# A change to a kernel

A Trainium2 kernel in raw Bass. Each change is traced through the code before it is run; then its result is given, and at the end why.

## The inputs

From the reference program:

~~~python
D_MODEL = 1024
BATCH = 1
SEQ = 512
DEPTH = 2
GRID_W = 64
CTX_LEN = 256
N_MIXERS = 2
N_A_LAYERS = (DEPTH + 1) // 2
N_B_LAYERS = DEPTH // 2
CHUNK = 64
EPS = 1e-6
N_MOD = 6
A_HEADS = 8
A_DK = D_MODEL // 16
A_DV = D_MODEL // 8
A_PROJ = 2 * A_HEADS * A_DK + 2 * A_HEADS * A_DV + 4 * A_HEADS
CONV_W = 5
B_HEADS = 8
B_DK = D_MODEL // B_HEADS
B_DV = D_MODEL // B_HEADS
B_PROJ = 2 * B_HEADS * B_DK + 2 * B_HEADS * B_DV
ROPE_BASE = 10000.0
N_EXPERTS = 16
EXPERT_FF = D_MODEL
CAPACITY_FACTOR = 2
DEPTH_2 = 1
MIX_WIDTH = D_MODEL
DA_HEADS = 4
DA_QK_DIM = 64
DA_V_DIM = 2 * DA_QK_DIM
DA_WIDTH = DA_HEADS * DA_V_DIM
GLA_HEADS = 4
GLA_V_DIM = 64
GLA_K_DIM = GLA_V_DIM // 2
GLA_WIDTH = GLA_HEADS * GLA_V_DIM
GLA_GATE_RANK = 16
GLA_GATE_NORM = 16.0
GLA_CHUNK = 64
POOL_WINDOWS = (2, 4, 8, 16)
POOL_GROUPS = 4
POOL_WIDTH = MIX_WIDTH - DA_WIDTH - GLA_WIDTH
POOL_GROUP_DIM = POOL_WIDTH // POOL_GROUPS
DA_Q_COLS = DA_HEADS * 2 * DA_QK_DIM
DA_V_COLS = DA_WIDTH
def setup_inputs(seed=0):
    out = dict(first_inputs(seed))
    for name, value in second_inputs(seed + 1).items():
        if name != "x":
            out[name + "_2"] = value
    return out
def setup_inputs(seed=0):
    import zlib
    import numpy as np
    out = dict(_drawn_inputs(seed))
    spreads = {}
    factors = {'norm_mix_g': 4.553,
     'norm_ffn_g': 4.888,
     'mlstm_conv_b': 8.0,
     'mlstm_igate_b': 8.0,
     'mlstm_head_norm_g': 5.833,
     'ret_group_norm_g': 8.0,
     'lambda_vecs_2': 5.166,
     'gla_gate_b_2': 5.596}
    for name, (base, spread) in spreads.items():
        noise = np.random.default_rng([zlib.crc32(name.encode()), seed]).standard_normal(out[name].shape)
        drawn = base * np.exp(spread * noise) if base else spread * noise
        out[name] = jnp.asarray(drawn.astype(out[name].dtype))
    for name, factor in factors.items():
        out[name] = (out[name] * factor).astype(out[name].dtype)
    return out
~~~

## The kernel

This version passes the check below. Parts that the changes do not touch are left out, as marked.

~~~python
from contextlib import ExitStack
import numpy as np
import concourse.bass as bass
from concourse import mybir
F32 = mybir.dt.float32
U32 = mybir.dt.uint32
ACT = mybir.ActivationFunctionType
ALU = mybir.AluOpType
AX_X = mybir.AxisListType.X
P = 128
D = 1024
KT = D // P
LAT, CTX = 512, 256
TOK = LAT + CTX
LT, CT = LAT // P, CTX // P
TT = LT + CT
# ... lines 17 to 19 left out
HEADS = 8
A_DK, DV = 64, 128
# ... lines 22 to 65 left out
    def __init__(self, eng, sem, at=0):
        self.eng, self.sem, self.at = eng, sem, at
# ... lines 68 to 83 left out
        self.ones = sb("ones", [P, P])
    def col(self, name, n=0):
        return self.vec[:, VEC_AT[name] + n, :]
    def cols(self, name, n):
        at = VEC_AT[name]
        return self.vec[:, at:at + n, 0]
def square_sums(ctx, nc, K, name, parts, ready, sq=None, pairs=False):
    if sq is None:
        sq = ctx.enter_context(nc.sbuf_tensor(f"{name}_sq", [P, 2, TOK], F32))
    def squares(act, sig, c=None):
# ... lines 94 to 104 left out
        step = Steps(pool, sig["sq_summed"])
# ... lines 106 to 116 left out
        self.first = [0]
# ... lines 118 to 121 left out
        self.sig = Signals(nc, name)
        self.landed = [self.sig[f"landed_{s}"] for s in range(self.SLOTS)]
        self.at = 0
# ... lines 125 to 133 left out
    def fill(self, sp, free, limit=None):
# ... lines 135 to 148 left out
class Modulations:
    def __init__(self, nc, ctx, K, dram, sig, name, parts):
        sb = lambda n, s: ctx.enter_context(nc.sbuf_tensor(f"{name}_{n}", s, F32))
        pb = lambda n, s: ctx.enter_context(nc.psum_tensor(f"{name}_{n}", s, F32))
        self.K, self.dram, self.sig, self.parts = K, dram, sig, parts
        self.w = sb("ada_w", [P, KT, D])
        self.row = sb("ada_row", [P, D // 4])
        self.ps, self.ps_t = pb("ada_ps", [P, 512]), pb("ada_pst", [P, 512])
    def products(self, pe, n, landed):
        sig = self.sig
# ... lines 159 to 173 left out
        sig, K = self.sig, self.K
# ... lines 175 to 177 left out
        at = VEC_AT["ada_b"] + layer * 48 + part * KT
        bias = K.vec[:, at:at + KT, 0].rearrange("p (c b) -> p c b", b=2)
# ... lines 180 to 193 left out
    def __init__(self, nc, ctx, K, dram, sig, name, parts, room=None, blocks=None):
        sb = lambda n, s: ctx.enter_context(nc.sbuf_tensor(f"{name}_{n}", s, F32))
        self.K, self.dram, self.sig, self.parts = K, dram, sig, parts
        self.w = (sb("ada_w", [P, 2, D])[:] if room is None else room).rearrange("p q (c n) -> p q c n", c=4) \
            if blocks is None else blocks
        self.row = sb("ada_row", [P, D // 4])
        self.bank = bank = ctx.enter_context(nc.psum_tensor(f"{name}_ada_ps", [P, 512], F32))
# ... lines 201 to 208 left out
        sig = self.sig
# ... lines 210 to 219 left out
    def turn(self, pe, n):
        pe.wait_ge(self.sig["ada_row"], n + 1)
        for b in range(2):
            mm = pe.transpose(self.ps_t[:, b * P:(b + 1) * P], self.row[:, b * P:(b + 1) * P], self.K.ident[:])
        mm.then_inc(self.sig["ada_turned"], 1)
# ... lines 225 to 230 left out
        self.K, self.dram, self.sig, self.rooms = K, dram, Signals(nc, "late"), (sixth, last)
# ... lines 232 to 238 left out
        self.row, self.ps, self.ps_t = row, bank[:, 0:256], bank[:, 256:512]
    def tensor(self, pe):
        sig = self.sig
# ... lines 242 to 254 left out
        dve.tensor_copy(self.row[:], self.ps).then_inc(self.sig["row"], 1)
    def finish(self, dve):
        K = self.K
        dve.wait_ge(self.sig["turned"], 1)
        turned = self.ps_t.rearrange("p (b c r) -> p c b r", b=2, c=4)
        bias = K.cols("ada_b", KT).rearrange("p (c b) -> p c b", b=2)
# ... lines 261 to 263 left out
def first_stage(nc, K, dram, prefetch):
    sig = Signals(nc, "first")
    with ExitStack() as ctx:
# ... lines 267 to 269 left out
        root = K.total[:, 0:TT, 0]
        halves = ((0, KT // 2), (KT // 2, KT))
        with nc.Block() as block:
# ... lines 273 to 300 left out
            def _(pe):
                pe.wait_ge(sig["ones"], 1)
                for k in range(KT):
                    pe.wait_ge(sig["squared"], k + 1)
                    rows = slice(32 * (k % 4), 32 * (k % 4) + 32)
                    for a, b in BOTH:
                        mm = pe.matmul(ps_q[rows, a:b], K.ones[:, 0:32], K.h[:, k, a:b], start=(k < 4), stop=(k >= 4),
                                       skip_group_check=True)
# ... lines 309 to 324 left out
def dense(nc, K, dram, name, feed, rhs, segments, evacuate, by_token=0, engine="vector", beside=None, limit=None, between=None):
# ... lines 326 to 328 left out
    sig = Signals(nc, name)
# ... lines 330 to 401 left out
def seven(nc, K, dram, name, feed, rhs, sums, evacuate, make=True, by_token=False, mods=(), room=None, on_scalar=None,
# ... lines 403 to 408 left out
    per = half // P if by_token else 1
    items = [(g, t) for g in range(groups) for t in range(per)]
    N = width if by_token else half
    sig = Signals(nc, name)
# ... lines 413 to 428 left out
    with ExitStack() as ctx:
        S = ctx.enter_context(nc.sbuf_tensor(f"{name}_s", [P, 2, 3, hk, width], F32))
        keep = ctx.enter_context(nc.sbuf_tensor(f"{name}_keep", [P, 4, N], F32))
        first, fifth, U, V = (keep[:, n] for n in range(4))
        ps = ctx.enter_context(nc.psum_tensor(f"{name}_ps", [P, 7, 512], F32))
        side = SideModulations(nc, ctx, K, dram, sig, name, mods, room) if mods else None
        bank = lambda c, n: ps[:, 6 if n == 3 else 3 * (c % 2) + n, 0:N]
# ... lines 436 to 439 left out
        with nc.Block() as block:
# ... lines 441 to 460 left out
            def _(pe):
# ... lines 462 to 465 left out
                for c, (g, t) in enumerate(items):
# ... lines 467 to 470 left out
                    for at, p in enumerate(order(c)):
# ... lines 472 to 503 left out
                        for k in range(hk):
# ... lines 505 to 507 left out
                            mm = pe.matmul(bank(c, b), lhs, mov, start=(begin and k == 0), stop=(k == hk - 1),
                                           skip_group_check=True)
# ... lines 510 to 607 left out
def silu_behind(out, width):
    def first(act, n, a, b, psum):
# ... lines 610 to 622 left out
class Norm:
    def __init__(self, K, segments, gain, shift, given=False, late=None):
        self.K, self.segments, self.gain, self.shift, self.given, self.late = K, segments, gain, shift, given, late
        self.tiles = segments[-1][1] // P
    def begin(self, nc, ctx, sig, name, ps, columns):
        self.sig, self.ps, self.columns = sig, ps, columns
        sb = lambda n, s: ctx.enter_context(nc.sbuf_tensor(f"{name}_{n}", s, F32))
        self.root = sb("norm_root", [P, TT])
# ... lines 631 to 634 left out
        K, sig = self.K, self.sig
# ... lines 636 to 645 left out
    def scalar(self, act, meanwhile=None):
        K, sig = self.K, self.sig
        if not self.given:
            act.wait_ge(sig["norm_summed"], 1)
            act.activation(self.root[:, 0:self.tiles], self.columns[:, 0:self.tiles], ACT.Sqrt, bias=K.col("eps"),
                           scale=1.0 / D).then_inc(sig["norm_root"], 1)
# ... lines 652 to 661 left out
    def vector(self, dve):
        K, sig, n = self.K, self.sig, self.tiles
        inverse = K.total[:, 0:n, 0]
        if not self.given:
            inverse = self.root[:, 0:n]
# ... lines 667 to 681 left out
class DoubleNorm:
    def __init__(self, K, once):
        self.K, self.once = K, once
    def begin(self, nc, ctx, sig, name, ps, columns):
        self.sig, self.ps = sig, ps
# ... lines 687 to 696 left out
    def scalar(self, act):
        K, sig = self.K, self.sig
        act.wait_ge(sig["norm_mean"], 1)
        act.activation(self.s[:], self.mean[:], ACT.Sqrt, bias=K.col("eps"), scale=1.0 / D).then_inc(sig["norm_root"], 1)
        act.wait_ge(sig["norm_spread"], 2)
        act.activation(self.once[:], self.ps[:, LAT:2 * LAT], ACT.Copy).then_inc(sig["once"], 1)
    def vector(self, dve):
        K, sig = self.K, self.sig
        step = Steps(dve, sig["norm_dve"])
        r = K.total[:, 0:LT, 0]
        spread = lambda col: (K.ident[:].unsqueeze(1).to_broadcast([P, LT, P]), col.unsqueeze(2).to_broadcast([P, LT, P]))
# ... lines 708 to 713 left out
        dve.tensor_tensor(self.diag[:, 0], *spread(self.s[:]), ALU.mult).then_inc(sig["norm_diag"], 1)
        dve.tensor_tensor(self.diag[:, 1], *spread(r), ALU.mult).then_inc(sig["norm_diag"], 1)
        dve.wait_ge(sig["norm_spread"], 1)
        for k in range(KT):
            dve.scalar_tensor_tensor(K.h[:, k, 0:LAT], K.x[:, k, 0:LAT], self.gains[:, k, :], self.ps[:, 0:LAT],
                                     ALU.mult, ALU.mult).then_inc(sig["normed"], 1)
        dve.wait_ge(sig["once"], 1)
def modulated_norm(K, layer, part, segments, given=False, late=None):
# ... lines 722 to 724 left out
    squares, sums = square_sums(ctx, nc, K, name, [(k, 0, width) for k in range(KT)],
                                lambda eng, sig, u: eng.wait_ge(sig["c12" if u % 2 == 0 else "c21"], u // 2 + 1), pairs=True)
    return {"scalar": squares, "gpsimd": sums}
def add_gated(K, layer, part):
    def evacuate(dve, step, n, a, b, psum, extra):
        cuts = [a] + [LAT] * (a < LAT < b) + [b]
        for a0, b0 in zip(cuts, cuts[1:]):
            gate = K.mod[:, layer, int(a0 >= LAT), (3 * part + 2) * KT + n, :]
# ... lines 733 to 738 left out
def log_sigmoid_on_vector(dve, steps, sig, key, z, y, s, t, out, scale=1.0):
    steps(dve.scalar_tensor_tensor(y, z, -1.0, z, ALU.mult, ALU.max))
    dve.sem_inc(sig[key + "_abs"], 1)
# ... lines 742 to 752 left out
def log_sigmoid_on_scalar(act, sig, key, y):
    act.wait_ge(sig[key + "_abs"], 1)
    act.activation(y, y, ACT.Exp, scale=-1.0).then_inc(sig[key + "_exp"], 1)
def route(nc, K, dram, layer, nt, streams, router, router_landed, ids, norm, prefetch):
    name = f"route{layer}"
    T = nt * P
    sig = Signals(nc, name)
    with ExitStack() as ctx:
# ... lines 761 to 773 left out
        table = sb("table", [P, 1])
        pb = lambda n, s: ctx.enter_context(nc.psum_tensor(f"{name}_{n}", s, F32))
# ... lines 776 to 884 left out
def experts_stage(nc, K, dram, layer, segments):
    nt = LT if len(segments) == 1 else TT
    both = nt == TT
# ... lines 888 to 904 left out
    with ExitStack() as ctx:
# ... lines 906 to 911 left out
        sig = Signals(nc, name)
# ... lines 913 to 923 left out
        with ExitStack() as sub:
            sbs = lambda n, s: sub.enter_context(nc.sbuf_tensor(f"{name}_{n}", s, F32))
# ... lines 926 to 933 left out
            sq = ring[:, 0:2].rearrange("p s m d -> p (s m d)").rearrange("p (n t) -> p n t", t=LAT)
            table = sbs("table", [P, 1])
# ... lines 936 to 966 left out
            with nc.Block() as block:
# ... lines 968 to 996 left out
                def _(pe):
                    def add_alone(e, batch):
# ... lines 999 to 1001 left out
                        if both:
                            for u in batch:
                                r, dt = units[u]
                                t0, t1, _, _ = streams[r]
                                for tt in range(t0, t1):
                                    pe.matmul(ps[:, room(u), (tt - t0) * P:(tt - t0 + 1) * P],
                                              acc_tok[:, tt, dt * P:(dt + 1) * P], K.ident[:], start=(tt == t0), stop=False,
                                              skip_group_check=True)
# ... lines 1010 to 1022 left out
                    def add_last(batch):
                        for u in batch:
                            if u >= BANKS:
                                pe.wait_ge(sig["summed"], u - BANKS + 1)
                        spread_result(batch, last_y, LAST % 2, bank, True, "turned")
                    def token_sums(batch):
                        for u in batch:
                            r, dt = units[u]
                            t0, t1, _, _ = streams[r]
                            pe.wait_ge(sig["squared"], u + 1)
                            for q in range(t1 - t0):
                                mm = pe.matmul(ps[32 * q:32 * q + 32, 7, r * P:(r + 1) * P], weigh[:, dt],
                                               sq[:, u % 8, q * P:(q + 1) * P], start=(u == 0), stop=(dt == KT - 1),
                                               skip_group_check=True)
# ... lines 1037 to 1084 left out
                def _(act):
                    def gate(e):
                        act.wait_ge(sig["w_used"], used_up(e, GATE))
                        if e >= 1:
                            act.wait_ge(sig["hid"], e)
                        ins = act.activation(silu[:, 0:2].rearrange("p g c -> p (g c)"), lat_ps(GATE), ACT.Silu)
                        if both:
                            ins = act.activation(silu[:, 2], ctx_ps(GATE), ACT.Silu)
                        ins.then_inc(sig["silu"], 1)
# ... lines 1094 to 1106 left out
                    for u, (r, dt) in enumerate(units):
                        t0, t1, _, _ = streams[r]
                        act.wait_ge(sig["summed"], u + 1)
                        if u >= 8:
                            act.wait_ge(sig["sq_summed"], u - 7)
                        act.activation(sq[:, u % 8, 0:span(u)], K.x[:, dt, t0 * P:t1 * P], ACT.Square).then_inc(sig["squared"], 1)
# ... lines 1113 to 1120 left out
                    act.activation(K.total[:, 0:nt, 0], sums_by_token[:, :, 0], ACT.Sqrt, bias=K.col("eps"),
                                   scale=1.0 / D).then_inc(sig["root"], 1)
                @block.vector
                def _(dve):
# ... lines 1125 to 1198 left out
                    for u in range(len(units)):
# ... lines 1200 to 1202 left out
                        add(u, bank(u)).then_inc(sig["summed"], 1)
                    dve.wait_ge(sig["root"], 1)
# ... lines 1205 to 1214 left out
def mlstm_gates(nc, ctx, K, dram, w, landed, gate_rows, gate_tok, v, chunks):
# ... lines 1216 to 1233 left out
    def turn(pe, sig):
        pe.wait_ge(sig["m_exp"], 1)
        for n, u, rows in ((0, 0, gate_rows[:, 0]), (0, 1, gate_rows[:, 2]), (1, 0, weights[:, 1])):
            for tt in range(TT):
                mm = pe.transpose(turned[n][:, u * TT + tt], rows[:, tt * P:(tt + 1) * P], K.ident[0:R, 0:R])
        mm.then_inc(sig["turned"], 1)
# ... lines 1240 to 1246 left out
    def chain(dve, sig):
        step = Steps(dve, sig["dve"])
# ... lines 1249 to 1253 left out
        for kind, (t, bias) in enumerate(((ig, "ig_b"), (fg, "fg_b"))):
# ... lines 1255 to 1281 left out
        dve.sem_inc(sig["rows"], 1)
# ... lines 1283 to 1319 left out
    sig = chunks["sig"]
# ... lines 1321 to 1325 left out
def mlstm_attention(nc, K, dram, qk, v, o, gate_room, gate_tok, room, chunks):
    sig, E, W, decay = (chunks[n] for n in ("sig", "E", "W", "decay"))
# ... lines 1328 to 1331 left out
    with ExitStack() as ctx:
# ... lines 1333 to 1338 left out
        pb = lambda n, s: ctx.enter_context(nc.psum_tensor(f"mlstm_{n}", s, F32))
        ps_s, ps_o, ps_u = pb("pss", [P, 1024]), pb("pso", [P, 4, 512]), pb("psu", [P, 2, 512])
# ... lines 1341 to 1352 left out
        with nc.Block() as block:
# ... lines 1354 to 1370 left out
            def _(pe):
# ... lines 1372 to 1403 left out
                def outs(h, q):
# ... lines 1405 to 1407 left out
                    if n >= 2:
                        pe.wait_ge(sig["normed"], n - 1)
# ... lines 1410 to 1417 left out
                    for b in range(2):
                        t = 2 * q + b
                        for d in range(2):
                            if place[d][t]:
                                mm = pe.matmul(out(n)[:, b, d], W[p % 2][half(h), d, tile(t)],
                                               state[half(h), p % 2, d, place[d][t] - 1], start=False, stop=True,
                                               skip_group_check=True)
# ... lines 1425 to 1450 left out
            def _(act):
                def exps(h, d, tiles):
                    act.wait_ge(sig["masked"], h + 1)
                    for t in tiles:
                        ins = act.activation(E[:, h % 4, d, tile(t)], E[:, h % 4, d, tile(t)], ACT.Exp,
                                             bias=gate_tok[:, t, 32 * d + h:32 * d + h + 1])
                    if d == 1 and t == TT - 1:
                        ins.then_inc(sig["exped"], 1)
                def first(h, q):
# ... lines 1460 to 1463 left out
                    ins.then_inc(sig["first"], 1)
                def squares(h, tiles):
                    act.wait_ge(sig["normed"], unit(h, 3))
                    for t in tiles:
                        if h:
                            act.wait_ge(sig["squared"], TT * (h - 1) + t + 1)
                        act.activation(K.sumsq[:, tile(t)], y[:, h, t], ACT.Square, accum_out=ss[:, h, t:t + 1]
                                       ).then_inc(sig["squared"], 1)
                def root(p):
                    act.wait_ge(sig["squared"], TT * (2 * p + 2))
                    act.activation(ss[:, 2 * p:2 * p + 2], ss[:, 2 * p:2 * p + 2], ACT.Sqrt, bias=K.col("eps"),
                                   scale=1.0 / DV).then_inc(sig["root"], 1)
# ... lines 1476 to 1500 left out
            def _(dve):
                step = Steps(dve, sig["dve"])
                def weigh(h):
# ... lines 1504 to 1510 left out
                    dve.sem_inc(sig["used"], 1)
                def scale_k(p):
# ... lines 1513 to 1521 left out
                    dve.sem_inc(sig["used"], 1)
# ... lines 1523 to 1544 left out
                def invert(h, q):
# ... lines 1546 to 1551 left out
                    dve.reciprocal(rv, rv).then_inc(sig["r"], 1)
                def second(h, q):
                    n = unit(h, q)
                    dve.wait_ge(sig["r"], n + 1)
                    dve.wait_ge(sig["first"], n + 1)
# ... lines 1557 to 1559 left out
                    ins.then_inc(sig["normed"], 1)
                def scale_y(h):
                    if h % 2 == 0:
                        dve.wait_ge(sig["root"], h // 2 + 1)
                        dve.reciprocal(ss[:, h:h + 2], ss[:, h:h + 2]).then_inc(sig["inverted"], 1)
# ... lines 1565 to 1567 left out
                def gate(h):
                    dve.wait_ge(sig["filled"], turn_of[f"y{h}"] + 1)
                    dve.scalar_tensor_tensor(o[:, h], ps_s[:, 0:TOK], K.col("head_norm_g", h), o[:, h], ALU.mult,
                                             ALU.mult).then_inc(sig["used"], 1)
# ... lines 1572 to 1610 left out
def mlstm_layer(nc, K, dram):
    with ExitStack() as ctx:
# ... lines 1613 to 1624 left out
        with ExitStack() as sub:
            sbs = lambda n, s: sub.enter_context(nc.sbuf_tensor(f"mlstm_{n}", s, F32))
# ... lines 1627 to 1629 left out
            def evacuate_o(act, sig, n, ps, done):
                act.activation(o[:, n], ps[:, 0:TOK], ACT.Sigmoid).then_inc(done, 1)
# ... lines 1632 to 1638 left out
        halves = four_sums((K.h[:].rearrange("p k t -> p (k t)"), 4, TOK // 2))
        seven(nc, K, dram, "mout", feed, o, halves, add_gated(K, 0, 0), mods=[(1, 0), (1, 1)],
              beside=sums_beside(ctx, nc, K, "mout", TOK))
        feed.release()
def mlstm_projections(nc, K, dram, feed, qk, v, o, gate_room, gate_w, gate_w_landed):
    with ExitStack() as ctx:
# ... lines 1645 to 1651 left out
        with ExitStack() as early:
            CTX_AT, WIDE = LAT + 4, TOK + 2
            halves = four_sums((o[:].rearrange("p k t -> p (k t)"), 4, TOK // 2))
# ... lines 1655 to 1690 left out
            def silu(act, sig, c, before=1):
                if c >= before:
                    act.wait_ge(sig["conv"], PER_PAIR * (c + 1 - before))
                    for n in (2 * c - 2, 2 * c - 1):
                        act.activation(qk[:, n, 0:TOK], qk[:, n, 0:TOK], ACT.Silu, bias=K.col("conv_b", n))
# ... lines 1696 to 1705 left out
            def evacuate_v(dve, step, tt, c, psum, extra):
                by_head = lambda t: None if t is None else t.rearrange("p (h c) -> p h c", h=2)
                return plus(dve, v[:, tt, 2 * c:2 * c + 2, 0:DV], by_head(psum), by_head(extra))
# ... lines 1709 to 1713 left out
class Rope:
    def __init__(self, nc, ctx, dram, v):
        sb = lambda n, s: ctx.enter_context(nc.sbuf_tensor(f"rope_{n}", s, F32))
        self.dram = dram
# ... lines 1718 to 1725 left out
    def turn(self, dve, sig, x, u):
        step = Steps(dve, sig["rope"], 3 * u)
        wide = lambda t: t[:].unsqueeze(1).to_broadcast([P, 4, LAT])
        xv = x[:, 4 * u:4 * u + 4, 0:LAT]
        dve.wait_ge(sig[f"swapped_{u}"], 64)
        step(dve.tensor_tensor(self.swapped[:, u], self.swapped[:, u], wide(self.sin), ALU.mult))
        step(dve.tensor_tensor(xv, xv, wide(self.cos), ALU.mult))
        step(dve.tensor_tensor(xv, xv, self.swapped[:, u], ALU.add))
# ... lines 1734 to 1739 left out
    def turn_k(self, k):
        def work(dve, sig, c):
            if c in (1, 2):
                dve.wait_ge(sig["rope_tables"], 32)
                self.turn(dve, sig, k, c - 1)
        return work
    def load_q(self, q):
        def work(pool, sig):
            self.swap(pool, sig, q)
            pool.wait_ge(sig["means"], 1)
            for tt in range(TT):
                pool.tensor_tensor(self.by_head[:, tt], self.by_head[:, tt],
                                   self.mean[:, tt].unsqueeze(2).to_broadcast([P, HEADS, DV]), ALU.subtract)
        return work
    def turn_q(self, q):
        def work(dve, sig, c):
            if c == 0:
                dve.tensor_reduce(self.mean[:], self.by_head, AX_X, ALU.add).then_inc(sig["added"], 1)
                dve.wait_ge(sig["added"], 1)
                dve.tensor_scalar(self.mean[:], self.mean[:], 1.0 / DV, None, ALU.mult).then_inc(sig["means"], 1)
            elif c < 3:
                self.turn(dve, sig, q, c - 1)
        return work
def retention_layer(nc, K, dram):
    SCALE = DV ** -0.5
    NL, NC = 7 * P, 5 * P
    with ExitStack() as ctx:
# ... lines 1767 to 1769 left out
        k = sb("k", [P, HEADS, TOK])
# ... lines 1771 to 1774 left out
        halves = four_sums((flat(q), 2, TOK // 2), (flat(g), 2, TOK // 2))
# ... lines 1776 to 1781 left out
        with ExitStack() as sub:
            rope = Rope(nc, sub, dram, v)
            seven(nc, K, dram, "rq", feed, latents, tails(K), add_into(q), after=rope.turn_k(k),
                  beside={"gpsimd": rope.load_k(k)})
            first, others = silu_behind(g, LAT)
            seven(nc, K, dram, "rg", feed, latents, tails(K), add_into(g), make=False, on_scalar=first, after=rope.turn_q(q),
                  beside={"gpsimd": rope.load_q(q), "scalar": others}, limit=feed.first[4] + 2)
        sig = Signals(nc, "ret")
        with ExitStack() as sub:
            sbs = lambda n, s: sub.enter_context(nc.sbuf_tensor(f"reta_{n}", s, F32))
            idle = feed.slots[:, 2:4].rearrange("p s n -> p (s n)")
            tables, at = [], 0
            for width in (NL, NL, NL, NC, NC):
                tables.append(idle[:, at:at + width])
                at += width
            later, sooner, once, ctx_f, ctx_b = tables
            logg, la, lb, lc = (sbs(n, [P, 16]) for n in ("logg", "la", "lb", "lc"))
# ... lines 1799 to 1805 stand in the diff
            side = SideModulations(nc, sub, K, dram, sig, "ret", [(1, 2), (1, 3), (1, 4), (1, 5)],
                                   blocks=K.x[:, :, LAT:TOK].rearrange("p (q c) n -> p q c n", q=2))
            with nc.Block() as block:
                @block.sync
# ... lines 1810 to 1815 stand in the diff
                def _(pe):
                    def mix(h):
                        pe.wait_ge(sig["weighted"], TT * (h + 1))
                        if h >= 2:
                            pe.wait_ge(sig["copied"], h - 1)
                        for j in range(TT):
# ... lines 1822 to 1837 stand in the diff
                                pe.wait_ge(sig["weighted"], u - 3)
# ... lines 1839 to 1851 stand in the diff
                    act.wait_ge(sig["tables"], 80)
# ... lines 1853 to 1866 stand in the diff
                        act.activation(lat_w[:], later, ACT.Copy, scale=logg[:, h:h + 1]).then_inc(sig["lat_later"], 1)
                        act.wait_ge(sig["lat_log"], h + 1)
                        act.activation(lat_w[:], lat_w[:], ACT.Exp).then_inc(sig["lat_exp"], 1)
# ... lines 1870 to 1882 stand in the diff
                    log_sigmoid_on_vector(dve, step, sig, "g", K.cols("decay_logit", 16), la[:], lb[:], lc[:], logg[:])
                    dve.sem_inc(sig["logg"], 1)
                    dve.wait_ge(sig["tables"], 80)
                    def gate(h):
                        dve.wait_ge(sig["squared"], h + 1)
                        step(dve.scalar_tensor_tensor(y[:, h], ps_y[:, h % 2], K.col("ret_gn_g", h), g[:, h], ALU.mult,
# ... lines 1889 to 1898 stand in the diff
                                                      ALU.mult, ALU.add))
                        dve.sem_inc(sig["lat_log"], 1)
                        dve.wait_ge(sig["lat_exp"], h + 1)
                        step(dve.tensor_tensor(lat_w[:], lat_w[:], once, ALU.mult))
                        dve.wait_ge(sig["ctx_exp"], h + 1)
                        step(dve.tensor_tensor(ctx_w[:], ctx_w[:], ctx_x[:], ALU.add))
                        if h >= 2:
                            dve.wait_ge(sig["mixed"], h - 1)
                        for j in range(TT):
                            dve.wait_ge(sig["scores"], h * TT + j + 1)
                            w = lat_w[:, (3 - j) * P:(3 - j) * P + LAT] if j < LT else ctx_w[:, (5 - j) * P:(5 - j) * P + LAT]
                            dve.scalar_tensor_tensor(prob[:, h % 2, j], ps_s[:, (h * TT + j) % 4], SCALE, w, ALU.mult,
                                                     ALU.mult).then_inc(sig["weighted"], 1)
# ... lines 1912 to 1927 stand in the diff
        feed.release()
def hybrid_tables(nc, ctx, dram, mixed):
    sb = lambda n, s: ctx.enter_context(nc.sbuf_tensor(f"hyt_{n}", s, F32))
    NB = 5 * P
    T = {"w_lr": sb("w_lr", [P, KT, 32]), "gla_gate_w": sb("gate_w", [P, P]), "keep": sb("keep", [P, LAT]),
         "causal": sb("causal", [P, P]), "heads": sb("heads", [P, GLA_HEADS * GLA_DV]), "reverse": sb("reverse", [P, P]),
         "spread": sb("spread", [P, 4, 32]), "back": sb("back", [P, 3, P]), "rel_bias": sb("rel", [32, DA_HEADS])}
    T["pool_w"] = sb("pool_w", [P, 2, P])
    flat = mixed[:].rearrange("p k t -> p (k t)")
    T["bucket"], T["never"], T["by_dist"] = flat[0:32, 0:NB], flat[0:DA_HEADS, NB:2 * NB], flat[0:DA_HEADS, 2 * NB:3 * NB]
    T["slanted"] = mixed[:, 4:8]
    def load(pool, sig):
        for n in ("w_lr", "bucket", "rel_bias", "never", "gla_gate_w", "spread", "back", "reverse", "keep", "causal", "heads"):
            dst = T[n] if n in ("bucket", "never") else T[n][:]
            pool.dma_start(dst, dram[n]).then_inc(sig["tables"], 16)
        pool.memset(T["pool_w"][:], 0.0).then_inc(sig["pool_clear"], 1)
        pool.wait_ge(sig["pool_clear"], 1)
        for g in range(4):
            rows = slice(64 * (g % 2), 64 * (g % 2) + 64)
# ... lines 1947 to 1950 left out
def hybrid_mixers(nc, K, dram, feed, f, v, mixed, T, sig):
    H, C, PAD = DA_HEADS, GLA_CHUNK, 16
# ... lines 1953 to 1955 left out
    with ExitStack() as ctx:
        sb = lambda n, s: ctx.enter_context(nc.sbuf_tensor(f"hym_{n}", s, F32))
        bias = sb("bias", [P, H, LAT])
        s, wt, diag = sb("s", [P, 3, 2, LAT]), sb("wt", [P, 2, LT, P]), sb("diag", [P, 2, 2, P])
        top, total, inverse = sb("top", [P, 2, 2]), sb("total", [P, 2, 2]), sb("inverse", [P, 2, 2])
        lam, lam2, prod, minus = sb("lam", [P, 2]), sb("lam2", [P, 1]), sb("prod", [P, 2, DA_QK]), sb("minus", [P, P])
        gain, rq, root = sb("gain", [P, 1]), sb("rq", [P, 4 * H, 2]), sb("root", [P, LAT])
# ... lines 1963 to 1971 left out
        share = K.h[:, 0:4, LAT:TOK]
        halves = lambda t: t.rearrange("p (a n) -> p a n", a=2)
        head_sq = lambda h: K.x[:, 2 * h:2 * h + 2, LAT:TOK]
        gla_sq = (to_end, b)
        qk_sq = lambda u: s[:, u // 2, u % 2] if u < 6 else bias[:, u - 6]
        by_chunk = lambda t: t[:].rearrange("p (n c) -> p n c", c=C)
        group = lambda h: slice(32 * h, 32 * h + 32)
        with nc.Block() as block:
            @block.sync
            def _(sp):
# ... lines 1982 to 1988 left out
                for c in range(3):
                    if feed.asked < feed.first[-1]:
# ... lines 1991 to 1993 left out
            def _(pe):
# ... lines 1995 to 2005 left out
                def spread_k(h):
                    if h >= 2:
                        pe.wait_ge(sig["k_scaled"], h - 1)
                    pe.matmul(ps[:, 2 + h % 2], T["back"][group(h), 2], root[group(h)], start=True,
                              stop=True).then_inc(sig["k_spread"], 1)
                def reverse_bias(h):
                    pe.wait_ge(sig[f"slanted_{h}"], 16)
                    if h >= 2:
                        pe.wait_ge(sig["bias"], h - 1)
                    pe.matmul(ps[:, 4 + h % 2], T["reverse"][:], T["slanted"][:, h], start=True,
                              stop=True).then_inc(sig["reversed"], 1)
                def scores(u):
# ... lines 2018 to 2020 left out
                    for m in range(2):
                        rows = slice(DA_QK * m, DA_QK * (m + 1))
                        pe.matmul(ps[:, 2 + 2 * (u % 2) + m, 0:(i + 1) * P], f[rows, h, i * P:(i + 1) * P],
                                  f[rows, H + h, 0:(i + 1) * P], start=True, stop=True).then_inc(sig["scores"], 1)
                def turn(u):
                    h, i = units[u]
                    pe.wait_ge(sig["diag"], 2 * (u + 1))
                    if u >= 1:
                        pe.wait_ge(sig["turned_out"], u)
                    for j in range(i + 1):
                        for m in range(2):
                            mm = pe.matmul(ps[:, 6, j * P:(j + 1) * P], s[:, u % 3, m, j * P:(j + 1) * P], diag[:, u % 2, m],
                                           start=(m == 0), stop=(m == 1))
                    mm.then_inc(sig["turned"], 1)
                def mix(u):
                    h, i = units[u]
                    pe.wait_ge(sig["turned_out"], u + 1)
                    pe.wait_ge(sig["v"], LT * (h // 2 + 1))
                    if u % LT == 0 and h >= 1:
                        pe.wait_ge(sig["out"], h)
                    to = ps[:, 7, i * P:(i + 1) * P] if u < NUM - 1 else ps[:, 2, 0:P]
                    for j in range(i + 1):
                        mm = pe.matmul(to, v[:, j, h * P:(h + 1) * P], wt[:, u % 2, j], start=(j == 0), stop=(j == i))
                    mm.then_inc(sig["mixed"], 1)
# ... lines 2045 to 2050 left out
                def linear_scores(h):
# ... lines 2052 to 2055 left out
                    rows = slice(GLA_DK * h, GLA_DK * (h + 1))
# ... lines 2057 to 2060 left out
                def outer(n):
# ... lines 2062 to 2065 left out
                    rows = slice(C * (n % 2), C * (n % 2 + 1))
# ... lines 2067 to 2075 left out
                def linear_mix(pair):
# ... lines 2077 to 2079 left out
                    for t in range(LT):
                        for n in (2 * t, 2 * t + 1):
                            pe.matmul(to[:, n * C:(n + 1) * C], state(n)[:, pair * P:(pair + 1) * P],
                                      q_dec[:, n * C:(n + 1) * C], start=(n % 2 == 0), stop=False, skip_group_check=True)
                        for h in (2 * pair, 2 * pair + 1):
                            rows = slice(GLA_DV * (h % 2), GLA_DV * (h % 2 + 1))
                            mm = pe.matmul(to[rows, t * P:(t + 1) * P], v[:, t, H * P + h * GLA_DV:H * P + (h + 1) * GLA_DV],
                                           att[:, h, t * P:(t + 1) * P], start=False, stop=True, skip_group_check=True)
                    mm.then_inc(sig["linear_mixed"], 1)
                def sum_first():
                    pe.wait_ge(sig["head_squared"], H - 1)
                    pe.wait_ge(sig["linear_squared"], 2)
                    for h in range(H - 1):
                        mm = pe.matmul(ps[group(h), 1], T["spread"][:, 2], head_sq(h), start=True, stop=(h == 2),
                                       skip_group_check=True)
                    for n in range(2):
                        mm = pe.matmul(ps[group(n), 1], T["spread"][:, 3], gla_sq[n][:], start=False, stop=True,
                                       skip_group_check=True)
# ... lines 2098 to 2105 left out
                def sum_last(part):
                    pe.wait_ge(sig["head_squared"], H + part)
                    a, e = ((P, LAT), (0, P))[part]
                    sq = head_sq(H - 1)
                    for c in range(2):
                        a0, e0 = max(a, 256 * c), min(e, 256 * c + 256)
                        if a0 < e0:
                            mm = pe.matmul(ps[group(H - 1), (3, 5)[part], a0:e0], T["spread"][:, 2],
                                           sq[:, c, a0 - 256 * c:e0 - 256 * c], start=(c == a // 256), stop=True,
                                           skip_group_check=True)
                    mm.then_inc(sig["last_summed"], 1)
                def spread_last(part):
                    pe.wait_ge(sig["last_inverse"], part + 1)
                    a, e = ((P, LAT), (0, P))[part]
                    pe.matmul(ps[:, (4, 6)[part], a:e], T["back"][group(H - 1), 0], last_root[group(H - 1), a:e], start=True,
                              stop=True).then_inc(sig["last_spread"], 1)
# ... lines 2122 to 2131 left out
                for u in range(2 * H):
                    h = u % H
                    pe.wait_ge(sig["qk_squared"], u + 1)
                    mm = pe.matmul(ps[group(h), 6], T["spread"][:, u // H], qk_sq(u), start=(u < H), stop=(u >= H),
                                   skip_group_check=True)
# ... lines 2137 to 2156 left out
                pe.wait_ge(sig["bias"], H)
# ... lines 2158 to 2205 left out
            def _(act):
# ... lines 2207 to 2211 left out
                def keep_bias(h):
                    act.wait_ge(sig["reversed"], h + 1)
                    act.activation(bias[:, h], ps[:, 4 + h % 2], ACT.Copy).then_inc(sig["bias"], 1)
                def make_diag(u):
                    act.wait_ge(sig["inverse"], u + 1)
                    for m in range(2):
                        act.activation(diag[:, u % 2, m], (K.ident, minus)[m][:], ACT.Copy,
                                       scale=inverse[:, u % 2, m:m + 1]).then_inc(sig["diag"], 1)
# ... lines 2220 to 2233 left out
                def keep_head(h):
# ... lines 2235 to 2237 left out
                    act.activation(head_sq(h), halves(mixed[:, h]), ACT.Square).then_inc(sig["head_squared"], 1)
# ... lines 2239 to 2249 left out
                def keep_pool(t):
                    act.wait_ge(sig["pool_product"], t + 1)
                    act.activation(mixed[:, 6 + t], ps[:, (t + 1) % 2], ACT.Copy,
                                   scale=K.col("pool_scale", t)).then_inc(sig["pool_out"], 1)
                def keep_linear(pair):
# ... lines 2255 to 2257 left out
                    act.activation(gla_sq[pair][:], mixed[:, 4 + pair], ACT.Square).then_inc(sig["linear_squared"], 1)
                for u in range(2 * H):
                    act.activation(qk_sq(u), f[:, u], ACT.Square).then_inc(sig["qk_squared"], 1)
# ... lines 2261 to 2263 left out
                act.activation(root[:], ps[:, 6], ACT.Sqrt, bias=K.col("eps")).then_inc(sig["qk_root"], 1)
                keep_v(1)
                act.wait_ge(sig["z_abs"], 1)
                act.activation(ya[:], ya[:], ACT.Exp, scale=-1.0).then_inc(sig["z_exp"], 1)
# ... lines 2268 to 2275 left out
                for u in range(NUM):
# ... lines 2277 to 2302 left out
                    if u == 14:
                        act.wait_ge(sig["first_summed"], 1)
                        act.activation(root[0:96], ps[0:96, 1], ACT.Sqrt, bias=K.col("eps")[0:96]).then_inc(sig["first_root"], 1)
# ... lines 2306 to 2309 left out
                for part, (a, e) in enumerate(((P, LAT), (0, P))):
                    act.wait_ge(sig["last_summed"], part + 1)
                    act.activation(last_root[group(H - 1), a:e], ps[group(H - 1), (3, 5)[part], a:e], ACT.Sqrt,
                                   bias=K.col("eps")[group(H - 1)]).then_inc(sig["last_root"], 1)
            @block.vector
            def _(dve):
# ... lines 2316 to 2362 left out
                dve.tensor_tensor(gain[:], K.col("q_norm_g"), K.col("k_norm_g"), ALU.mult).then_inc(sig["gain"], 1)
                dve.tensor_scalar(K.col("subln_g"), K.col("subln_g"), 1.0 - LAM_INIT, None, ALU.mult).then_inc(sig["gain"], 1)
# ... lines 2365 to 2373 left out
                dve.reciprocal(root[:], root[:]).then_inc(sig["qk_inverse"], 1)
# ... lines 2375 to 2386 left out
                dve.wait_ge(sig["bias"], H)
                for u, (h, i) in enumerate(units):
# ... lines 2389 to 2391 left out
                    for m in range(2):
                        dve.wait_ge(sig["scores"], 2 * u + m + 1)
                        dve.scalar_tensor_tensor(s[:, u % 3, m, 0:n], ps[:, 2 + 2 * (u % 2) + m, 0:n], rq[:, i * H + h, m:m + 1],
                                                 bias[:, h, n0:n0 + n], ALU.mult, ALU.add).then_inc(sig["biased"], 1)
                    if u >= 1:
                        dve.wait_ge(sig["exp"], 2 * u)
                        dve.reciprocal(inverse[:, (u - 1) % 2], total[:, (u - 1) % 2]).then_inc(sig["inverse"], 1)
# ... lines 2399 to 2421 left out
                    elif u == 10:
                        grow(7)
                        dve.sem_inc(sig["states"], 1)
# ... lines 2425 to 2431 left out
                dve.reciprocal(inverse[:, (NUM - 1) % 2], total[:, (NUM - 1) % 2]).then_inc(sig["inverse"], 1)
                dve.wait_ge(sig["first_root"], 1)
                dve.reciprocal(root[0:96], root[0:96]).then_inc(sig["first_inverse"], 1)
# ... lines 2435 to 2437 left out
                for part, (a, e) in enumerate(((P, LAT), (0, P))):
                    dve.wait_ge(sig["last_root"], part + 1)
                    r = last_root[group(H - 1), a:e]
                    dve.reciprocal(r, r).then_inc(sig["last_inverse"], 1)
                scale_first(3)
                scale_first(4)
                for part, (a, e) in enumerate(((P, LAT), (0, P))):
                    dve.wait_ge(sig["last_spread"], part + 1)
# ... lines 2446 to 2448 left out
            def _(pool):
# ... lines 2450 to 2469 left out
                pool.sem_inc(sig["pooled"], 1)
        feed.done()
def hybrid_block(nc, K, dram, out):
# ... lines 2473 to 2484 left out
        sig = Signals(nc, "hym")
# ... lines 2486 to 2497 left out
    with ExitStack() as ctx:
        feed = Feed(nc, ctx, "feed_f", [(dram["ffn_gate"], KT, CHUNK_COLS), (dram["ffn_up"], KT, CHUNK_COLS),
                                        (dram["ffn_down"], FT, P)])
        ff = ctx.enter_context(nc.sbuf_tensor("ff", [P, FT, LAT], F32))
        product = ctx.enter_context(nc.sbuf_tensor("ff_product", [P, 4, LAT // 2], F32))
        first, others = silu_behind(ff, LAT)
# ... lines 2504 to 2529 left out
        K = Kept(nc, ctx)
# ... lines 2531 to 2536 left out
def constants():
# ... lines 2538 to 2573 left out
    spread = np.zeros((P, 4, 32), f)
    back = np.zeros((P, 3, P), f)
    spread[p, 0, upper] = spread[p, 1, 2 + upper] = spread[p, 3, 1 + upper] = 1.0 / 64
# ... lines 2577 to 2596 left out
    two = lambda v: np.concatenate([v.reshape(64, 1)] * 2, 0)
# ... lines 2598 to 2646 left out
def kernel(**inputs):
# ... lines 2648 to 2651 left out
    dram = {n: nc.dram_tensor(f"in_{n}", v.shape, F32, kind="ExternalInput").ap() for n, v in arrays.items()}
    for layer in range(DEPTH):
        for n in ("h_rows", "acc") if layer == 0 else ("h_rows",):
            dram[f"{n}{layer}"] = nc.dram_tensor(f"{n}{layer}", (4 * (TOK if layer == 0 else LAT), D // 4), F32).ap()
# ... lines 2656 to 2663 left out
~~~

## The check

Each version is built for the chip and then run in the instruction-level simulator with its race detector on. The run must end, and the outputs must be finite and agree with the reference within bounds. A version can fail by a data race, a semaphore race, a deadlock, NaN or inf, wrong values, a read of memory that it has not written, or a refusal by the build. The simulator fills memory that was never written with NaN and refuses most reads of bytes that still belong to an earlier tile. The race detector takes semaphore waits and drains, with what follows from them, as order. Queue order serves between TensorE's matmuls and transposes, except in the row-tile case below; on another engine it does not order a compute instruction's write after an earlier compute instruction's read, whatever the distance. It also counts as data races, when nothing orders them, two engines on one PSUM bank and 32-partition quadrant, reads included; two matmuls from different row tiles of one tiling mode into one bank and quadrant; and two Pool instructions in which different Q7 cores both read or both write the same 16 partitions, the cores being counted from each operand's start partition. A wait on an engine's compute instruction covers its earlier compute instructions. Most reads of SBUF or PSUM bytes last written under another tensor's name are refused, padding included.

## Change 1, to the kernel above

~~~diff
--- before.py
+++ after.py
@@ -1799,7 +1799,12 @@
             lat_w, ctx_w = sbs("lat_w", [P, NL]), sbs("ctx_w", [P, NC])
             ctx_x = sbs("ctx_x", [P, NC])
             prob = sbs("prob", [P, 2, TT, LAT])
-            sq, rstd = sbs("sq", [P, LAT]), sbs("rstd", [P, LAT])
+            rstd = sbs("rstd", [P, LAT])
+            sq = lambda h: K.h[:, 2 * (h % 4):2 * (h % 4) + 2, LAT:TOK]
+            means, back, table = sbs("means", [P, 4, 32]), sbs("back", [P, 3, P]), sbs("table", [P, 1])
+            group = lambda h: slice(32 * (h % 4), 32 * (h % 4) + 32)
+            HALVES = ((0, LAT // 2), (LAT // 2, LAT))
+            last_spread = lambda n, h: ps_s[:, 2 * n + h // 2, (h % 2) * (LAT // 2):(h % 2 + 1) * (LAT // 2)]
             ps_s = sub.enter_context(nc.psum_tensor("ret_pss", [P, 4, 512], F32))
             ps_y = sub.enter_context(nc.psum_tensor("ret_psy", [P, 2, 512], F32))
             ps_n = sub.enter_context(nc.psum_tensor("ret_psn", [P, 512], F32))
@@ -1810,6 +1815,8 @@
                 def _(sp):
                     for t, n in ((later, "later"), (sooner, "sooner"), (once, "once"), (ctx_f, "ctx_f"), (ctx_b, "ctx_b")):
                         sp.dma_start(t, dram[n]).then_inc(sig["tables"], 16)
+                    for t, n in ((means, "spread"), (back, "back")):
+                        sp.dma_start(t[:], dram[n]).then_inc(sig["norm_tables"], 16)
                     for m in range(2 * HEADS):
                         side.load(sp, m)
                 @block.tensor
@@ -1822,16 +1829,24 @@
                             mm = pe.matmul(ps_y[:, h % 2], v[:, j, h * DV:(h + 1) * DV], prob[:, h % 2, j],
                                            start=(j == 0), stop=(j == TT - 1))
                         mm.then_inc(sig["mixed"], 1)
-                    def sum_squares(h):
-                        pe.wait_ge(sig["squared"], h + 1)
+                    def sum_squares(first):
+                        pe.wait_ge(sig["norm_tables"], 32)
+                        pe.wait_ge(sig["squared"], first + 4)
+                        if first:
+                            pe.wait_ge(sig["normed"], 4)
+                        for h in range(4):
+                            mm = pe.matmul(ps_n[group(h)], means[:, 2], sq(h), start=True, stop=True, skip_group_check=True)
+                        mm.then_inc(sig["summed"], 1)
+                    def spread(h):
+                        pe.wait_ge(sig["inverse"], 1)
                         if h >= 1:
-                            pe.wait_ge(sig["root"], h)
-                        pe.matmul(ps_n[:], K.ones[:], sq[:], start=True, stop=True).then_inc(sig["summed"], 1)
+                            pe.wait_ge(sig["normed"], h)
+                        pe.matmul(ps_n[:], back[group(h), 0], rstd[group(h)], start=True, stop=True).then_inc(sig["spread"], 1)
                     for h in range(HEADS):
-                        if h >= 2:
-                            if h % 2 == 0:
-                                side.turn(pe, h // 2 - 1)
-                            sum_squares(h - 2)
+                        if h >= 2 and h % 2 == 0:
+                            side.turn(pe, h // 2 - 1)
+                        if h == 5:
+                            sum_squares(0)
                         for j in range(TT):
                             u = h * TT + j
                             if u >= 4:
@@ -1839,13 +1854,21 @@
                             pe.matmul(ps_s[:, u % 4], k[:, h, j * P:(j + 1) * P], q[:, h], start=True,
                                       stop=True).then_inc(sig["scores"], 1)
                         side.piece(pe, 2 * h)
+                        if h >= 6:
+                            spread(2 * h - 12)
                         if h >= 1:
                             mix(h - 1)
+                        if h >= 6:
+                            spread(2 * h - 11)
                         side.piece(pe, 2 * h + 1)
-                    sum_squares(HEADS - 2)
+                    mix(HEADS - 1)
                     side.turn(pe, HEADS // 2 - 1)
-                    mix(HEADS - 1)
-                    sum_squares(HEADS - 1)
+                    sum_squares(4)
+                    for n, (a, b) in enumerate(HALVES):
+                        pe.wait_ge(sig["inverse"], 2 + n)
+                        for h in range(4):
+                            pe.matmul(last_spread(n, h), back[group(h), 0], rstd[group(h), a:b], start=(h % 2 == 0), stop=True,
+                                      skip_group_check=True).then_inc(sig["spread"], 1)
                 @block.scalar
                 def _(act):
                     log_sigmoid_on_scalar(act, sig, "g", la[:])
@@ -1853,14 +1876,12 @@
                     act.wait_ge(sig["logg"], 1)
                     def square(h):
                         act.wait_ge(sig["mixed"], h + 1)
-                        if h >= 1:
-                            act.wait_ge(sig["summed"], h)
-                        act.activation(sq[:], ps_y[:, h % 2], ACT.Square).then_inc(sig["squared"], 1)
-                    def root(h):
-                        act.wait_ge(sig["summed"], h + 1)
-                        if h >= 1:
-                            act.wait_ge(sig["normed"], h)
-                        act.activation(rstd[:], ps_n[:], ACT.Sqrt, bias=K.col("eps"), scale=1.0 / DV).then_inc(sig["root"], 1)
+                        if h >= 4:
+                            act.wait_ge(sig["summed"], 1)
+                        act.activation(sq(h), ps_y[:, h % 2].rearrange("p (a n) -> p a n", a=2), ACT.Square).then_inc(sig["squared"], 1)
+                    def root(n):
+                        act.wait_ge(sig["summed"], n + 1)
+                        act.activation(rstd[:], ps_n[:], ACT.Sqrt, bias=K.col("eps")).then_inc(sig["root"], 1)
                     for h in range(HEADS):
                         if h >= 1:
                             act.wait_ge(sig["weighted"], TT * h)
@@ -1870,13 +1891,13 @@
                         act.activation(ctx_w[:], ctx_f, ACT.Exp, scale=logg[:, h:h + 1])
                         act.activation(ctx_x[:], ctx_b, ACT.Exp,
                                        scale=logg[:, HEADS + h:HEADS + h + 1]).then_inc(sig["ctx_exp"], 1)
-                        if h >= 2:
-                            root(h - 2)
+                        if h == 5:
+                            root(0)
                         if h >= 1:
                             square(h - 1)
-                    root(HEADS - 2)
+                    act.activation(table[:], K.col("eps"), ACT.Sqrt)
                     square(HEADS - 1)
-                    root(HEADS - 1)
+                    root(1)
                 @block.vector
                 def _(dve):
                     step = Steps(dve, sig["dve"])
@@ -1889,10 +1910,8 @@
                                                       ALU.mult))
                         dve.sem_inc(sig["copied"], 1)
                     def normalise(h):
-                        dve.wait_ge(sig["root"], h + 1)
-                        step(dve.reciprocal(rstd[:], rstd[:]))
-                        step(dve.tensor_tensor(y[:, h], y[:, h], rstd[:], ALU.mult))
-                        dve.sem_inc(sig["normed"], 1)
+                        dve.wait_ge(sig["spread"], h + 1)
+                        dve.tensor_tensor(y[:, h], y[:, h], ps_n[:], ALU.mult).then_inc(sig["normed"], 1)
                     for h in range(HEADS):
                         dve.wait_ge(sig["lat_later"], h + 1)
                         step(dve.scalar_tensor_tensor(lat_w[:], sooner, logg[:, HEADS + h:HEADS + h + 1], lat_w[:],
@@ -1912,16 +1931,26 @@
                             if j == 2 and h >= 2 and h % 2 == 0:
                                 side.finish(dve, h // 2 - 1)
                         dve.wait_ge(sig["weighted"], TT * (h + 1))
-                        if h >= 2:
-                            normalise(h - 2)
+                        if h >= 6:
+                            normalise(2 * h - 12)
                         if h >= 1:
                             gate(h - 1)
+                        if h == 5:
+                            dve.wait_ge(sig["root"], 1)
+                            dve.reciprocal(rstd[:], rstd[:]).then_inc(sig["inverse"], 1)
+                        if h >= 6:
+                            normalise(2 * h - 11)
                         if h % 2:
                             side.keep_row(dve, h // 2)
+                    gate(HEADS - 1)
                     side.finish(dve, HEADS // 2 - 1)
-                    normalise(HEADS - 2)
-                    gate(HEADS - 1)
-                    normalise(HEADS - 1)
+                    dve.wait_ge(sig["root"], 2)
+                    for a, b in HALVES:
+                        dve.reciprocal(rstd[:, a:b], rstd[:, a:b]).then_inc(sig["inverse"], 1)
+                    for n, (a, b) in enumerate(HALVES):
+                        for h in range(4):
+                            dve.wait_ge(sig["spread"], 4 + 4 * n + 2 * (h // 2) + 2)
+                            dve.tensor_tensor(y[:, 4 + h, a:b], y[:, 4 + h, a:b], last_spread(n, h), ALU.mult)
         sig.release()
         seven(nc, K, dram, "rout", feed, y, four_sums((flat(k), 4, LAT // 2)), add_gated(K, 1, 0),
               beside=sums_beside(ctx, nc, K, "rout", LAT))
~~~

### Trace

1. The diff, hunk by hunk.
- Hunk 1: `sq` becomes a view of `K.h[:, 2(h%4):2(h%4)+2, 512:768]`; new SBUF `means` [P,4,32], `back` [P,3,P], `table`; `group(h)`, `HALVES`, `last_spread(n, h)` on `ps_s`.
- Hunk 2: DMAs of `spread` and `back` into `means`, `back`; new semaphore `norm_tables`.
- Hunk 3: `sum_squares(first)` writes four quadrants of `ps_n`; new `spread(h)` writes all of `ps_n`; semaphores `inverse`, `spread`; call at h = 5.
- Hunk 4: `spread(0..3)` at h = 6, 7; tail reordered; eight matmuls into `last_spread`.
- Hunk 5: `square` and `root` waits change; `scale=1.0 / DV` removed.
- Hunk 6: `root(0)` at h = 5, a Sqrt into `table`, `root(1)`.
- Hunk 7: `normalise` waits `spread` and reads `ps_n`.
- Hunk 8: reciprocals of `rstd`, new tail on `y[:, 4:8]`.

2. Tables. Shapes equal `T["spread"]` [P,4,32] and `T["back"]` [P,3,P]. Two DMAs of 16 give 32, and `pe.wait_ge(sig["norm_tables"], 32)` is the full count, ahead of every TensorE read of either. The added SBUF is about 2 KiB against 2 KiB freed from `sq`. The lines that fill `spread[:, 2]` and `back[:, 0]` are left out, so whether 1/128 replaces the removed scale cannot be read.

3. `sq(h)`. Does ScalarE overwrite squares still being read? `square(0..3)` fill slots 0 to 3 at loop trips 1 to 4. `sum_squares(0)` at PE trip 5 waits `squared >= 4`. `square(4)` reuses slot 0 behind `act.wait_ge(sig["summed"], 1)`, which fires on the last of the four matmuls. `sum_squares(4)` waits `squared >= 8`. The bytes are written under the name `K.h` before each read. Whether `y` or a table also lives in `K.h[:, :, 512:768]` is in lines left out. Shapes: [128, 2, 256] on both sides of the Square, 512 columns into one bank.

4. First round on `ps_n` and `rstd`. The four matmuls have `start=True` on quadrants 0 to 3; the Trainium skill, "PSUM — Partial Sum Buffer", says a first matmul clears bits only on the quadrants it writes, so the sums stand. `root(0)` waits `summed >= 1`; the reciprocal at DVE trip 5 waits `root >= 1`; `spread(0)` waits `inverse >= 1`, so it follows the ScalarE read of `ps_n`. `spread(h)` uses partitions 32h to 32h+31, a different row tile for each h, into one bank. Are they apart? `spread(1)` waits `normed >= 1`, and `normalise(0)` waited `spread >= 1`; likewise 2 and 3. The chain holds. `sum_squares(4)` waits `normed >= 4`, after `spread(3)` and its reader. `root(1)` waits `summed >= 2`, so its write of `rstd` follows every `spread` read and the first reciprocal.

5. Deadlock? PE trip 5: `squared >= 4` needs ACT trip 4, which needs `weighted >= 24` and `mixed >= 4`; `mix(3)` is in PE trip 4, earlier. ACT `root(0)` at trip 5 needs only that sum. PE trip 6: scores 36 to 41, then `spread(0)` needs the reciprocal at DVE trip 5, after `gate(4)` (`squared >= 5`, ACT trip 5). DVE trip 6: `normalise(0)` needs `spread(0)`; `gate(5)` needs `mix(5)`, issued before `spread(1)`; `normalise(1)` needs `spread(1)`, which needs `normed >= 1`. Trip 7: `spread(2)` needs `normed >= 2` from trip 6, `mix(6)` needs `copied >= 5`. Tail: `mix(7)` needs `copied >= 6`; `square(7)`, `gate(7)`, `sum_squares(4)`, `root(1)` follow in a line. No cycle appears in the printed waits; the bodies of `side.piece` and `side.finish` are left out.

6. VectorE neighbours. `normalise(0)` reads `y[:, 0]` written by `gate(0)` through `step`. The tail reciprocals touch disjoint halves of `rstd` after `root >= 2`, raising `inverse` to 2 and 3. ScalarE's last read of `ps_y` precedes `gate(7)` by `squared >= 8`. The Sqrt into `table` writes a tile nobody reads. The tail multiplies carry no increment; how the block end orders them against `rout` is not traced here.

7. Tail writes into `ps_s` after earlier reads. The last score readers raise `weighted` to 48, and `mix(7)` waits `weighted >= TT * 8` = 48 on the PE queue before the tail. That closes the write after read.

8. Tail addresses. `last_spread(n, h)` is bank `2n + h // 2`, columns `(h % 2) * 256` onward, all 128 partitions.
- n = 0: h = 0 bank 0, 0:256; h = 1 bank 0, 256:512; h = 2 bank 1, 0:256; h = 3 bank 1, 256:512.
- n = 1: the same on banks 2 and 3.
DVE waits `4 + 4n + 2(h // 2) + 2`: 6, 6, 8, 8, 10, 10, 12, 12. `spread` stands at 4 after the loop and ends at 12, so each read follows both writers of its bank, and VectorE never shares a bank with a TensorE write. With `start=(h % 2 == 0)` the odd head finds its bits clear and overwrites, provided the even head ran first.

9. Tail row tiles. The operands are `back[group(h), 0]` and `rstd[group(h), a:b]`: partitions 0 to 31 for h = 0, 32 to 63 for h = 1. The Trainium skill, "TensorE: Matmul & The Clock Gate", takes the row position from where the operands start in SBUF and says such 32-row matmuls run concurrently. So h = 0 and h = 1 are row tiles 0 and 1 of one tiling mode (32 rows, 128 columns), both writing bank 0 on all four quadrants. Does anything separate them? The only wait, `pe.wait_ge(sig["inverse"], 2 + n)`, stands outside `for h in range(4)`. Each matmul increments `spread`, but TensorE never waits on `spread`. Disjoint columns give no relief: the Trainium skill, "PSUM — Partial Sum Buffer", states that different row tiles cannot access one bank at the same time and that software must synchronise them. The check withholds queue order across row tiles and counts such a pair as a data race. `skip_group_check=True` adds no wait. The pair recurs for h = 2, 3 in bank 1 and again in banks 2 and 3. In step 4 the same kind of matmul was held apart by `normed`; here no such line exists.

10. Weighing. Steps 2 to 7 close on printed waits, apart from table contents and aliasing of `K.h`, which rest on lines left out. The fault of step 9 is independent of schedule: two back-to-back matmuls from row tiles 0 and 1 enter bank 0 of `ps_s` with no wait between them. It is met inside the retention block, before outputs are compared, so it ranks above any error of scale. The forecast is a data race at the second matmul of the `last_spread` loop.

Verdict before the run: it fails with a data race (chance of passing: 5 in 100).

### Result

The version failed with a data race.

~~~text
PsumBankConflict: PSUM bank conflict (core 0): PE WRITE(ret_pss) and the earlier PE WRITE(ret_pss) both use PSUM bank 0, partitions 0-31, and nothing orders them: the earlier instruction is PE instruction #6873 and engine PE is only synchronized with PE instructions through #6872. PSUM collision: two Tensor Engine matmuls from different row tiles (stationary operands at SBUF partitions 0 and 32, tiling mode 32x128) write the same PSUM bank quadrant (partitions 0-127 and 0-127) without ordering. The PE array runs different row tiles of one tiling mode concurrently; on trn2 this is NRT error 1004 (PSUM_COLLISION) at 4 or more fp32 columns per matmul and silently wrong sums at 1-2 columns.
Prior Instruction I-12069 :  PE Matmult wait:S[ret_inverse]>=2 out=[dt.float32@ret_pss_set:[[2048, 128], [1, 256]]] in=[dt.float32@reta_rstd_set:[[512, 32], [1, 256]], dt.float32@reta_back_set:[[384, 32], [1, 128]]] start_tensor_calc=True stop_tensor_calc=True tile_size=(32, 128) tile_position=(0, 0)  update:S[ret_spread]++1
Current Instruction I-12070 :  PE Matmult out=[dt.float32@ret_pss_set+256:[[2048, 128], [1, 256]]] in=[dt.float32@reta_rstd_set+16384:[[512, 32], [1, 256]], dt.float32@reta_back_set+12288:[[384, 32], [1, 128]]] start_tensor_calc=False stop_tensor_calc=True tile_size=(32, 128) tile_position=(32, 0)  update:S[ret_spread]++1
~~~

## Trying a fix

Step 9 found this: instructions I-12069 and I-12070 are heads 0 and 1 of `last_spread(0, h)`, row positions 0 and 32, both in bank 0 of `ret_pss`. Each odd head needs a wait on the even head's `spread` increment, number `4 + 4 * n + h`.

~~~diff
--- before.py
+++ after.py
@@ -1868,4 +1868,6 @@
                         pe.wait_ge(sig["inverse"], 2 + n)
                         for h in range(4):
+                            if h % 2:
+                                pe.wait_ge(sig["spread"], 4 + 4 * n + h)
                             pe.matmul(last_spread(n, h), back[group(h), 0], rstd[group(h), a:b], start=(h % 2 == 0), stop=True,
                                       skip_group_check=True).then_inc(sig["spread"], 1)
~~~

The new waits ask for 5, 7, 9 and 11, each the count reached by the even head just issued, so no deadlock arises and both row tiles of every bank are ordered. VectorE's thresholds 6 to 12 are unchanged. The loop spreads are already separated by `normed`. The risks left are the table values and the use of `K.h`, which rest on left-out lines and may have been hidden by this race. Chance of passing: 86 in 100.

The patched version passed the check.

The run confirms the patch as a cure; it was not run on a chip. The waits at 5, 7, 9 and 11 give up the overlap inside each pair that shares a bank. As they hold the TensorE queue, they also keep head 2 behind head 0 and head 3 behind head 1, which write different banks; head 1 may still overlap head 2. "Each odd head needs a wait" is too strong: a layout with a bank for each row tile would also part the pair. `ps_s` has four banks for the eight outputs, so the second round would then share its banks with VectorE's reads of the first, and the two would have to be ordered. No second place needs mending, as `normed` orders the loop's `spread(h)`. No run tested a hunk alone.

## Why change 1 failed

The rule that decides is the one in step 9: different row tiles may not access one bank at the same time, and software must synchronise them. Before the change each norm matmul took all 128 rows of `K.ones` and `sq`, so no two 32-row tiles met in a bank.

A chip would be harmed too (not run): the message gives error 1004 at 4 or more fp32 columns per matmul, and these write 256.

The trace in hindsight. The forecast before the run of change 1 was right. Step 9 decided it, with the bank map of step 8. Steps 2, 3 and 5 rested on left-out lines: the contents of `spread[:, 2]` and `back[:, 0]`, other users of `K.h[:, :, LAT:TOK]`, and the `side` bodies; step 6 rested on how the block end orders the tail multiplies, which carry no increment. Step 10 names only the first two as open and says that steps 2 to 7 otherwise close on printed waits, which is false of steps 5 and 6. The patched version keeps all four and passes, so the simulator accepts them. The repeats in banks 1 to 3 were not reached by the failing run; the patched version puts a wait in each.

To carry over. When a change packs several matmul outputs into one PSUM bank, compare the start partitions of their operands: matmuls from different row tiles of one tiling mode whose outputs meet in one bank and 32-partition quadrant need separate banks, or a semaphore wait or an explicit drain between them, and disjoint columns do not help.
